# A change to a kernel

A Trainium2 kernel in raw Bass. Each change is traced through the code before it is run; then its result is given, and at the end why.

## The inputs

From the reference program:

~~~python
D_MODEL = 1024
BATCH = 1
SEQ = 1024
DEPTH = 2
DEC_BATCH = 1
DEC_SEQ = 64
PAST_LEN = 1024
CHUNK = 64
D_MIX = D_MODEL
A_WIDTH = D_MIX // 2
A_BLOCKS = 8
A_BLOCK_W = A_WIDTH // A_BLOCKS
CONV_W = 4
LRU_C = 8.0
B_HEAD_DIM = 64
B_WIDTH = D_MIX // 4
B_HEADS = B_WIDTH // B_HEAD_DIM
IDX_HEADS = 8
IDX_DIM = 32
TOPK_MAX = 256
C_HALF = 32
C_HEAD_DIM = 2 * C_HALF
C_WIDTH = D_MIX // 4
C_HEADS = C_WIDTH // C_HEAD_DIM
Q_BLOCK = 128
EPS = 1e-6
IN_SIZES = (A_WIDTH, A_WIDTH, B_WIDTH, B_WIDTH, B_WIDTH, B_WIDTH, IDX_HEADS * IDX_DIM, IDX_DIM, IDX_HEADS,
            C_WIDTH, C_WIDTH, C_WIDTH, C_WIDTH)
D_IN = sum(IN_SIZES)
kernel_name = 'hybrid_rglru_dsa_diffattn_stream_step'
~~~

The reference program's inputs, by name, type and shape:

~~~text
x_prompt: float32 [1, 1024, 1024]
x_sample: float32 [1, 64, 1024]
cache_a_conv: float32 [2, 1, 3, 512]
state_a_h: float32 [2, 1, 512]
cache_b_k: float32 [2, 1, 1024, 4, 64]
cache_b_v: float32 [2, 1, 1024, 4, 64]
cache_b_kidx: float32 [2, 1, 1024, 32]
cache_c_k: float32 [2, 1, 1024, 4, 64]
cache_c_v: float32 [2, 1, 1024, 4, 64]
norm_pre: float32 [2, 1024]
norm_post: float32 [2, 1024]
w_in: float32 [2, 1024, 3368]
w_out: float32 [2, 1024, 1024]
a_conv_w: float32 [2, 4, 512]
a_conv_b: float32 [2, 512]
a_rg_w: float32 [2, 8, 64, 64]
a_rg_b: float32 [2, 512]
a_in_w: float32 [2, 8, 64, 64]
a_in_b: float32 [2, 512]
a_lambda: float32 [2, 512]
c_lam_q1: float32 [2, 32]
c_lam_k1: float32 [2, 32]
c_lam_q2: float32 [2, 32]
c_lam_k2: float32 [2, 32]
c_subln: float32 [2, 64]
~~~

## The kernel

This version passes the check below. Parts that the changes do not touch are left out, as marked.

~~~python
import concourse.bass as bass
from concourse import mybir
from contextlib import ExitStack
DEPTH = 2
P = 128
DM = 1024
KT = DM // P
NPR, NSA = 1024, 64
N = NPR + NSA
NT = 9
SAMPLE = NT - 1
PAST = 1024
AW = 512
AJ = AW // P
TAPS = 4
AXW = (TAPS - 1) + NPR + (TAPS - 1) + NSA
ACW = AXW - (TAPS - 1)
AS0 = NPR + TAPS - 1
HB, DB = 4, 64
HC, DC = 4, 64
CHALF = 32
HI, DI = 8, 32
TOPK = 256
EPS = 1e-6
LRU_C = 8.0
BW = 256
UW = 256
BANK = 512
LOWEST = -3.4028234663852886e38
MASKED = -1e30
UNITS = ["iq", "ik", "ax0", "ax1", "ag0", "ag1", "ck", "cq", "bk", "bq", "bv", "bg", "cv", "cg"]
RING = 2
SIDE = [("iq", 0, 0), ("iq", 1, 0), ("ax0", 0, 0), ("ax0", 1, 0), ("ax0", 0, 1), ("ax0", 1, 1)]
XB = 4
C_CONVW, C_CONVB, C_RB, C_IB, C_LAM, C_BUF, C_H0 = 0, 16, 20, 24, 28, 32, 44
C_GPRE, C_INIT, C_LAMV, C_SUB = 48, 56, 58, 58 + 4 * CHALF
C_N = C_SUB + DC
def rows(t):
    return P if t < SAMPLE else NSA
def width(t):
    return P * (t + 1) if t < SAMPLE else PAST + NSA
def pieces(w):
    return [(c, min(BANK, w - c)) for c in range(0, w, BANK)]
def even_pieces(w):
    n = -(-w // BANK)
    assert w % (2 * n) == 0 or w == PAST + NSA
    return [(c, BANK * i, min(-(-w // n) + -(-w // n) % 2, w - c)) for i, c in
            enumerate(range(0, w, -(-w // n) + -(-w // n) % 2))]
SCORED = [t for t in range(NT) if width(t) > TOPK]
SC0, _at = {}, 0
# ... lines 51 to 53 left out
SCW = _at
IXW = SCW // 2 + N
ORDER = [2, SAMPLE, 3, 0, 1, 4, 5, 6, 7]
BITS = 31
SPLITS = [8, 8, BITS - 16]
FIRST_PROJ = 3
BACKLOG = 4
YTR = 2
def schedule():
# ... lines 63 to 67 left out
    def qk(i):
        return [("qk", i, m) for m in range(2 if units[i][1] == "C" else 1)]
    def some_proj():
        if not waiting:
            return []
        n, q = waiting.pop(0)
        return [("proj", n, q)] + ([("square", n)] if q == 3 else [])
    steps += qk(0)
    for i, (t, kind, h) in enumerate(units):
# ... lines 77 to 79 left out
        fill = []
        if i >= per * (ORDER.index(SAMPLE) + 1) + FIRST_PROJ and (kind == "C" or len(waiting) > BACKLOG):
            fill = some_proj()
        steps += nxt[:1]
# ... lines 84 to 94 left out
        if i % per == YTR and i >= per:
            steps.append(("ytr", i // per - 1))
            waiting += [(i // per - 1, q) for q in range(4)]
    steps.append(("pv", len(units) - 1))
    steps += [("rows", n) for n in finish]
    while waiting:
        f = some_proj()
        steps += f + ([("rows", f[-1][1])] if len(f) > 1 else [])
    steps.append(("ytr", NT - 1))
    waiting += [(NT - 1, q) for q in range(4)]
    while waiting:
        f = some_proj()
        steps += f + ([("rows", f[-1][1])] if len(f) > 1 else [])
    return units, steps
ATT, STEPS = schedule()
SLOTJOBS = [("xt", t) for t in range(NT)] + [("fm", "iq", 0), ("fm", "iq", 1), ("fm", "ik", 0), ("iw",)]
for _t in SCORED:
    SLOTJOBS += [("iqs", _t, 0), ("iqs", _t, 1)] if _t == SCORED[0] else []
    for _h in range(HI):
        SLOTJOBS.append(("ix", _t, _h))
        if _h in (3, 5) and _t != SCORED[-1]:
            SLOTJOBS.append(("iqs", SCORED[SCORED.index(_t) + 1], _h // 4))
SLOTJOBS += [("fm", u, s) for u in UNITS[2:6] for s in range(2)]
SLOTJOBS += [("ga", j, g) for j in range(AJ) for g in range(2)]
SLOTJOBS += [("fm", u, s) for u in UNITS[6:10] for s in range(2)]
TMG = [(0, 4), (4, 8), (8, 9)]
SLOTJOBS += [("tm", u, g) for u in UNITS[10:] for g in range(len(TMG))]
SLOTJOBS += [s for s in STEPS if s[0] == "qk"]
SLOT = {k: n for n, k in enumerate(SLOTJOBS)}
UNIT_END = {u: ("fm", u, 1) for u in UNITS[:10]} | {u: ("tm", u, 2) for u in UNITS[10:]} | {"ik": ("iw",)}
MAPS = [s for s in STEPS if s[0] == "qk"]
TJOB = {k: n for n, k in enumerate([s for s in STEPS if s[0] in ("tr", "ytr")])}
def groups_of(i):
    return -(-(-(-width(ATT[i][0]) // P)) // 4)
def build(nc, x0, w_in, acst, gate_w, npost, w_out, ckT, kidxT, vcache,
          y, o_k, o_ik, o_v, o_conv, o_h):
    f32, bf16, i32, u16 = mybir.dt.float32, mybir.dt.bfloat16, mybir.dt.int32, mybir.dt.uint16
    ALU = mybir.AluOpType
    ACT = mybir.ActivationFunctionType
    X = mybir.AxisListType.X
    ctx = ExitStack()
    with ctx:
        f32r = mybir.dt.float32r
        room = [nc.sbuf_base]
        def region(name, cols):
            at = (room[0] + 31) // 32 * 32
            room[0] = at + 4 * cols
            return nc.alloc_sbuf_tensor_at(name, [P, cols], f32, offset=at), at
        def rounded(name, cols, at):
            return nc.alloc_sbuf_tensor_at(name, [P, cols], f32r, offset=at)
        def sb(name, cols, dt=f32):
            at = (room[0] + 31) // 32 * 32
            room[0] = at + cols * (2 if dt == bf16 else 4)
            return nc.alloc_sbuf_tensor_at(name, [P, cols], dt, offset=at)
# ... lines 149 to 169 left out
        xnT = r_xn[:, :].rearrange("p (k n) -> p k n", k=KT)
# ... lines 171 to 181 left out
        ac = [r_vg[:, j * ACW:(j + 1) * ACW] for j in range(AJ)]
        tw = [r_vg[:, (AJ + j) * ACW:(AJ + j + 1) * ACW] for j in range(AJ)]
        tall = r_vg[:, AJ * ACW:2 * AJ * ACW]
        ax = [r_ax[:, j * AXW:(j + 1) * AXW] for j in range(AJ)]
# ... lines 186 to 209 left out
        wg = r_res[:, :].rearrange("p (j g n) -> p j g n", j=AJ, g=2)
# ... lines 211 to 233 left out
        ps = ctx.enter_context(nc.psum_tensor("ps", [P, 8 * BANK], f32))
# ... lines 235 to 238 left out
        SEMS = []
        def sem(name):
            s = ctx.enter_context(nc.semaphore(name))
            SEMS.append(s)
            return s
# ... lines 244 to 246 left out
        side_filled, side_drained = sem("side_filled"), sem("side_drained")
# ... lines 248 to 250 left out
        cst_in, wg_zero, wg_in = sem("cst_in"), sem("wg_zero"), sem("wg_in")
# ... lines 252 to 256 left out
        conv_done, cvl_done = sem("conv_done"), sem("cvl_done")
# ... lines 258 to 263 left out
        m2_ready, root_ready = sem("m2_ready"), sem("root_ready")
# ... lines 265 to 275 left out
        setup = ctx.enter_context(nc.semaphore("setup"))
        copied = [ctx.enter_context(nc.semaphore("copied%d" % t)) for t in range(NT)]
        with nc.Block() as block:
            @block.sync
            def _(sp):
                for t in range(NT):
                    sp.dma_start(y[P * t:P * t + rows(t), :], x0[P * t:P * t + rows(t), :]).then_inc(copied[t], 16)
# ... lines 283 to 301 left out
            def _(pool):
                nc.gpsimd.memset(ident[:, :], 0.0).then_inc(setup, 1)
                nc.gpsimd.memset(diagm[:, :], 0.0).then_inc(setup, 1)
                nc.gpsimd.memset(mhalf[:, :], -0.5)
                nc.gpsimd.memset(chunk[:, :], 0.0).then_inc(setup, 1)
                pool.wait_ge(setup, 3)
                nc.gpsimd.memset(chunk[0:64, 64:128], 1.0)
                nc.gpsimd.affine_select(out=ident[:, :], in_=ident[:, :], compare_op=ALU.not_equal, fill=1.0,
                                        base=0, pattern=[[-1, P]], channel_multiplier=1).then_inc(setup, 1)
                nc.gpsimd.affine_select(out=diagm[:, :], in_=diagm[:, :], compare_op=ALU.not_equal, fill=MASKED,
                                        base=0, pattern=[[-1, P]], channel_multiplier=1)
        def side_bank(job):
            n = SIDE.index(job)
            return ps[:, (6 + n % 2) * BANK:(7 + n % 2) * BANK]
        def on_slot(key, w=3 * BANK, r=P):
            slot = slot_ap[SLOT[key] % 2][0:r, :]
            if key[0] == "qk" and ATT[key[1]][0] != SAMPLE and SLOT[key] % 2:
                slot = slot[:, BANK:]
            return slot[:, 0:min(w, slot.shape[1])]
        def wait_filled(eng, key):
            n = SLOT[key]
            eng.wait_ge(filled[n % 2], n // 2 + 1)
        def wait_drained(eng, key):
            n = SLOT[key]
            eng.wait_ge(drained[n % 2], n // 2 + 1)
        def drains(ins, key):
            return ins.then_inc(drained[SLOT[key] % 2], 1)
        def tokens_ready(eng):
            wait_drained(eng, ("tm", UNITS[-1], 1))
            wait_drained(eng, ("tm", UNITS[-1], 2))
        def sample_v(kt, kind, h):
            col = {"B": 0, "C": 2}[kind] * BW + DB * h
            if kt < PAST // P:
                return vc[:, kt, (0 if kind == "B" else BW) + DB * h:(0 if kind == "B" else BW) + DB * (h + 1)], P
            return vg[0:NSA, SAMPLE, col:col + DB], NSA
# ... lines 337 to 368 left out
        def divide(dve, i, link):
# ... lines 370 to 373 left out
            if n >= 2 and kind == "C" and h == 0:
                dve.wait_ge(t_filled, TJOB[("ytr", n - 2)] + 1)
            if kind == "C" and h == 0 and n >= 1:
                dve.wait_ge(y_ready, 2 * n - 1)
            col = (BW if kind == "C" else 0) + DC * h
# ... lines 379 to 385 left out
        with nc.Fori(0, DEPTH) as layer:
            with nc.Block() as block:
                @block.sync
                def _(sp):
                    def load_x(t):
                        r0 = P * t
                        if t >= XB:
                            sp.wait_ge(xs_ready, t - XB + 1)
                        sp.wait_ge(copied[t], 16)
                        sp.dma_start(xt[t % XB][0:rows(t), :], y[r0:r0 + rows(t), :]).then_inc(x_in[t % XB], 16)
                    def load_unit(u):
                        if u >= RING:
                            wait_filled(sp, UNIT_END[UNITS[u - RING]])
                        sp.dma_start(ring[u % RING], w_in[layer, u]).then_inc(w_ready[u % RING], 16)
                    load_x(0)
                    sp.dma_start(cst[:, :], acst[layer]).then_inc(cst_in, 16)
                    for t in range(1, NT):
                        load_x(t)
                        if t == XB - 1:
                            load_unit(0)
                    load_unit(1)
# ... lines 407 to 409 left out
                    for half in range(2):
                        hp = slice(64 * half, 64 * half + 64)
                        sp.dma_start(wg[hp, :, :, 64 * half:64 * half + 64], gate_w[layer, half])\
                          .then_inc(wg_in, 16)
                    sp.dma_start(gpost[:, :], npost[layer]).then_inc(gpost_in, 16)
                    load_unit(2)
                    sp.wait_ge(ikf_ready, 1)
                    sp.dma_start(o_ik[layer], ikf[0:DI, :]).then_inc(ik_stored, 16)
                    for u in range(3, len(UNITS)):
                        load_unit(u)
                    wait_filled(sp, UNIT_END[UNITS[-1]])
                    sp.dma_start(kTc, ckT[layer]).then_inc(kc_in, 16)
                    sp.dma_start(vc, vcache[layer]).then_inc(kc_in, 16)
# ... lines 423 to 425 left out
                    sp.dma_start(o_h[layer], sm[:, 184:192]).then_inc(stored, 16)
                    wait_drained(sp, ("fm", "bk", 0))
                    wait_drained(sp, ("fm", "bk", 1))
                    sp.dma_start(o_k[layer, :, 0:2, :], qk[:, 4:6, :]).then_inc(stored, 16)
                    sp.dma_start(o_k[layer, :, 2:4, :], qk[:, 0:2, :]).then_inc(stored, 16)
                    tokens_ready(sp)
                    for n, c in enumerate((0, 2)):
                        sp.dma_start(o_v[layer, n, 0:NPR].rearrange("(t p) n -> p t n", p=P),
                                     vg[:, 0:SAMPLE, c * BW:(c + 1) * BW]).then_inc(stored, 16)
                        sp.dma_start(o_v[layer, n, NPR:N], vg[0:NSA, SAMPLE, c * BW:(c + 1) * BW]).then_inc(stored, 16)
                    last = max(i for i, (t, _, _) in enumerate(ATT) if t == SAMPLE)
                    def finish(n):
                        t = ORDER[n]
                        r, r0 = rows(t), P * t
                        if n >= 1:
                            sp.wait_ge(res_ready, n)
                        sp.dma_start(xres[0:r, :], y[r0:r0 + r, :]).then_inc(xres_in, 16)
                    def store(n):
                        t = ORDER[n]
                        r, r0 = rows(t), P * t
                        sp.wait_ge(res_ready, n + 1)
                        sp.dma_start(y[r0:r0 + r, :], res[0:r, :]).then_inc(y_stored, 16)
# ... lines 448 to 458 left out
                def _(pool):
                    steps = [0]
                    def link(ins):
                        steps[0] += 1
                        ins.then_inc(pool_step, 1)
                        pool.wait_ge(pool_step, steps[0])
# ... lines 465 to 473 left out
                    link(nc.gpsimd.tensor_scalar(sub2[:, :], cst[:, C_SUB:C_SUB + DC],
                                                 cst[:, C_INIT + 1:C_INIT + 2], None, ALU.mult))
                    wait_drained(pool, ("fm", "ax1", 0))
                    wait_drained(pool, ("fm", "ax1", 1))
                    for j in range(AJ):
                        nc.gpsimd.tensor_copy(cvl[:, j, 0, :], ax[j][:, NPR:NPR + 3])
                        ins = nc.gpsimd.tensor_copy(cvl[:, j, 1, :], ax[j][:, AXW - 3:AXW])
                    ins.then_inc(cvl_done, 1)
                    for j in range(AJ):
                        wait_drained(pool, ("ga", j, 1))
                        nc.gpsimd.tensor_tensor(ac[j], ac[j], tw[2 * (j % 2) + 1], ALU.mult).then_inc(gx_done, 1)
                        q = ax[j][:, 0:ACW]
                        pool.wait_ge(tanh_ready, j + 1)
# ... lines 487 to 489 left out
                    pool.wait_ge(gx_done, AJ)
                    pool.wait_ge(root_ready, 1)
                    for j in range(AJ):
                        nc.gpsimd.tensor_tensor(ac[j], ac[j], tw[j], ALU.mult).then_inc(u_ready, 1)
                    for j in range(AJ):
                        pool.wait_ge(h_ready, 2 * j + 2)
                        if j == 0:
                            wait_drained(pool, ("fm", "ag1", 0))
                            wait_drained(pool, ("fm", "ag1", 1))
                        nc.gpsimd.tensor_tensor(ag[:, j, 0:NPR], ag[:, j, 0:NPR], tw[j][:, 0:NPR], ALU.mult)
                        nc.gpsimd.tensor_tensor(ag[:, j, NPR:N], ag[:, j, NPR:N], tw[j][:, AS0:ACW],
                                                ALU.mult).then_inc(ya_ready, 1)
                    pool.wait_ge(sel_ready, len(SCORED))
                    nc.gpsimd.memset(qpc, 0.0)
                    nc.gpsimd.memset(qpb, 0.0).then_inc(qp_zero, 1)
# ... lines 505 to 507 left out
                    def pad_c(n):
                        t, r = ORDER[n], rows(ORDER[n])
                        if n:
                            wait_filled(pool, ("qk", 8 * n - 5, 1))
                        for g in range(4):
                            rg = slice(CHALF * g, CHALF * (g + 1))
                            ins = nc.gpsimd.tensor_copy(qpc[rg, g // 2, g % 2, :, 0:r],
                                                        qk[rg, QK0["cq"]:QK0["cq"] + 2, P * t:P * t + r])
                            if g < 3:
                                link(ins)
                        ins.then_inc(qc_ready, 1)
                        pool.wait_ge(qc_ready, n + 1)
                    def pad_b(n):
                        t, r = ORDER[n], rows(ORDER[n])
                        if n:
                            wait_filled(pool, ("qk", 8 * n - 1, 0))
                        for g in range(2):
                            rg = slice(DB * g, DB * (g + 1))
                            ins = nc.gpsimd.tensor_copy(qpb[rg, g, :, 0:r],
                                                        qk[rg, QK0["bq"]:QK0["bq"] + 2, P * t:P * t + r])
                            if g < 1:
                                link(ins)
                        ins.then_inc(qb_ready, 1)
                        pool.wait_ge(qb_ready, n + 1)
# ... lines 532 to 579 left out
                def _(act):
# ... lines 581 to 590 left out
                    act.wait_ge(sp_e, 1)
                    nc.scalar.activation(spt[:, 1, :], spt[:, 0, :], ACT.Exp, scale=-1.0).then_inc(sp_e, 1)
                    def evac_fm(u, s):
                        key = ("fm", u, s)
                        wait_filled(act, key)
                        src = on_slot(key, N)
                        if u == "iq":
                            act.wait_ge(side_filled, SIDE.index((u, s, 0)) + 1)
                            nc.scalar.activation(iq3[0][:, s, 0:BANK], side_bank((u, s, 0)), ACT.Copy)
                            nc.scalar.activation(iq3[0][:, s, BANK:N], src[:, BANK:N], ACT.Copy).then_inc(high_ready, 1)
                            return
                        if u == "ik":
                            nc.scalar.activation(ikf[0:DI, :], src[0:DI, :], ACT.Copy).then_inc(ikf_ready, 1)
                            nc.scalar.activation(iks[:, :], src, ACT.Copy).then_inc(high_ready, 1)
                            return
                        if u[:2] == "ax":
                            j = 2 * int(u[2]) + s
                            if (u, s, 0) not in SIDE:
                                nc.scalar.activation(ax[j][:, 3:3 + NPR], src[:, 0:NPR], ACT.Copy)
                            drains(nc.scalar.activation(ax[j][:, AXW - NSA:AXW], src[:, NPR:N], ACT.Copy), key)
                            return
                        elif u[:2] == "ag":
                            j = 2 * int(u[2]) + s
                            ins = nc.scalar.activation(ag[:, j, :], src, ACT.Silu)
                        else:
                            scale = {"cq": CHALF ** -0.5, "bq": DB ** -0.5}.get(u, 1.0)
                            ins = nc.scalar.activation(qk[:, QK0[u] + s, :], src, ACT.Copy, scale=scale)
                        drains(ins, key)
                    wait_drained(act, ("xt", NT - 2))
                    wait_drained(act, ("xt", NT - 1))
                    evac_fm("iq", 0)
                    evac_fm("iq", 1)
                    evac_fm("ik", 0)
                    wait_filled(act, ("iw",))
                    nc.scalar.activation(sm[:, 32:32 + SAMPLE * HI], on_slot(("iw",), SAMPLE * HI), ACT.Copy)
                    drains(nc.scalar.activation(sm[0:NSA, 32 + SAMPLE * HI:32 + NT * HI],
                                                on_slot(("iw",), NT * HI)[0:NSA, SAMPLE * HI:NT * HI], ACT.Copy),
                           ("iw",))
                    n = 0
                    def side_out(job):
                        u, s, p = job
                        act.wait_ge(side_filled, SIDE.index(job) + 1)
                        c0 = TAPS - 1 + BANK * p
                        nc.scalar.activation(ax[2 * int(u[2]) + s][:, c0:c0 + BANK], side_bank(job), ACT.Copy)\
                          .then_inc(side_drained, 1)
                    def stack_out(t, half):
                        key = ("iqs", t, half)
                        r = rows(t)
                        wait_filled(act, key)
                        if t in SCORED[2:] and half == 0:
                            wait_filled(act, ("ix", SCORED[SCORED.index(t) - 2], HI - 1))
                        src = on_slot(key).rearrange("p (g n) -> p g n", g=3)[:, 0:2, 0:2 * r]\
                            .rearrange("p g (c n) -> p g c n", c=2)
                        drains(nc.scalar.activation(iqs4[SCORED.index(t) % 2][:, 2 * half:2 * half + 2, :, 0:r], src,
                                                    ACT.Copy), key)
                    for t in SCORED:
                        if t == SCORED[0]:
                            stack_out(t, 0)
                            stack_out(t, 1)
                        for h in range(HI):
# ... lines 651 to 655 left out
                            pcs = even_pieces(w)
                            cn = pcs[0][2]
                            same = sum(1 for z in pcs if z[2] == cn)
                            src = on_slot(key, 3 * BANK, r).rearrange("p (b n) -> p b n", b=3)[:, 0:same, 0:cn]
                            dst = rl[n % 2][0:r, 0:same * cn].rearrange("p (b n) -> p b n", b=same)
                            scale = (DI ** -0.5) * (HI ** -0.5)
                            ins = nc.scalar.activation(dst, src, ACT.Relu, scale=scale)
                            if same < len(pcs):
                                c0, b0, cn = pcs[-1]
                                ins = nc.scalar.activation(rl[n % 2][0:r, c0:w], on_slot(key, b0 + cn, r)[:, b0:],
                                                           ACT.Relu, scale=scale)
                            drains(ins, key)
                            n += 1
                            if n % KT == 1 and n > 1 and 2 + n // KT <= len(SIDE):
                                side_out(SIDE[1 + n // KT])
                            if h in (3, 5) and t != SCORED[-1]:
                                stack_out(SCORED[SCORED.index(t) + 1], h // 4)
                    assert 2 + n // KT > len(SIDE)
                    for u in UNITS[2:6]:
                        for s in range(2):
                            evac_fm(u, s)
                    for j in range(AJ):
                        b = 2 * (j % 2)
                        for g, dst in enumerate((tw[b], tw[b + 1])):
                            key = ("ga", j, g)
                            if j >= 2:
                                act.wait_ge(decay_done if g == 0 else gx_done, j - 1)
                            wait_filled(act, key)
                            bias = cst[:, (C_RB, C_IB)[g] + j:(C_RB, C_IB)[g] + j + 1]
                            drains(nc.scalar.activation(dst, on_slot(key, ACW), ACT.Sigmoid, bias=bias), key)
                        if j == 0:
                            act.wait_ge(sp_ready, 1)
                        wait_drained(act, ("ga", j, 0))
                        if j == 0:
                            act.wait_ge(cvl_done, 1)
                        act.wait_ge(conv_done, j + 1)
                        nc.scalar.activation(ax[j][:, 0:ACW], tw[b], ACT.Exp, scale=nsp8[:, j:j + 1]).then_inc(ez_ready, 1)
                        act.wait_ge(ez_ready, j + 1)
                        nc.scalar.activation(tw[b], tw[b], ACT.Tanh, scale=sp4[:, j:j + 1]).then_inc(tanh_ready, 1)
                    for u in UNITS[6:8]:
                        for s in range(2):
                            evac_fm(u, s)
                    act.wait_ge(m2_ready, AJ)
                    nc.scalar.activation(tall, tall, ACT.Sqrt, scale=-1.0).then_inc(root_ready, 1)
                    for u in UNITS[8:10]:
                        for s in range(2):
                            evac_fm(u, s)
                    for u in UNITS[10:]:
                        for g, (t0, t1) in enumerate(TMG):
                            key = ("tm", u, g)
                            wait_filled(act, key)
                            if u == UNITS[10] and g == 0:
                                act.wait_ge(ya_ready, AJ)
                                act.wait_ge(hl_ready, 1)
                            r = rows(t0)
                            c = VG0[u] * BW
                            src = on_slot(key, (t1 - t0) * BW, r).rearrange("p (t n) -> p t n", n=BW)
                            fn = ACT.Silu if u[1] == "g" else ACT.Copy
                            drains(nc.scalar.activation(vg[0:r, t0:t1, c:c + BW], src, fn), key)
                    act.wait_ge(sel_ready, len(SCORED))
                    nmap = 0
                    for s in STEPS:
# ... lines 718 to 733 left out
                        elif s[0] == "ytr":
# ... lines 735 to 738 left out
                            src = tbank.rearrange("p (c n) -> p c n", c=4)[:, :, 0:r]
                            nc.scalar.activation(yTb[:, :, P * t:P * t + r], src, ACT.Copy).then_inc(t_drained, 1)
                        elif s[0] == "square":
                            n = s[1]
# ... lines 743 to 751 left out
                def _(dve):
                    steps = [0]
                    def link(ins):
                        steps[0] += 1
                        ins.then_inc(dve_step, 1)
                        dve.wait_ge(dve_step, steps[0])
# ... lines 758 to 765 left out
                    lam = cst[:, C_LAM:C_LAM + AJ]
                    vec.scalar_tensor_tensor(spt[:, 0, :], lam, -1.0, lam, ALU.mult, ALU.max).then_inc(sp_e, 1)
                    def scale_x(t):
                        r = rows(t)
                        dve.wait_ge(rs_ready, t + 1)
                        if t >= XB:
                            wait_filled(dve, ("xt", t - XB))
                        vec.tensor_scalar(xs[t % XB][0:r, :], xt[t % XB][0:r, :], rsx[0:r, t:t + 1], None,
                                          ALU.mult).then_inc(xs_ready, 1)
# ... lines 775 to 806 left out
                    for n, (u, c) in enumerate((("iq", 0), ("iq", 1), ("ik", 0))):
# ... lines 808 to 810 left out
                        if u == "iq":
                            high = iq3[0][:, c, :].bitcast(f32)
                            vec.tensor_tensor(iq3[1][:, c, 0:BANK], side_bank((u, c, 0)), high[:, 0:BANK],
                                              ALU.subtract).then_inc(side_drained, 1)
                            ins = vec.tensor_tensor(iq3[1][:, c, BANK:N], src[:, BANK:N], high[:, BANK:N],
                                                    ALU.subtract)
# ... lines 817 to 844 left out
                    def count(bound, last_inc):
                        for c, t in enumerate(SCORED):
                            b = bound if isinstance(bound, float) else bound[0:rows(t), c:c + 1]
                            ins = vec.tensor_scalar(unsel[t][0:rows(t), :], sc[t][0:rows(t), :], b, None,
                                                    ALU.is_ge, ALU.add, accum_out=cnt[0:rows(t), c:c + 1])
                        return ins
# ... lines 851 to 857 left out
                    def search(rounds):
                        base = steps[0]
                        per = 4
                        with dve.Fori(0, rounds) as i:
                            vec.scalar_tensor_tensor(cb, v, bitv, smask, ALU.bitwise_or, ALU.bitwise_xor)\
                               .then_inc(dve_step, 1)
                            dve.wait_ge(dve_step, i * per + (base + 1))
                            count(cb.bitcast(f32), None).then_inc(dve_step, 1)
                            dve.wait_ge(dve_step, i * per + (base + 2))
                            vec.tensor_scalar(kb, cnt, float(TOPK), bitf, ALU.is_ge, ALU.mult).then_inc(dve_step, 1)
                            dve.wait_ge(dve_step, i * per + (base + 3))
                            vec.tensor_tensor(v, v, kb, ALU.bitwise_or)
                            vec.tensor_scalar(bitv, bitf, 0.5, None, ALU.mult)
                            vec.tensor_scalar(bitf, bitf, 0.5, None, ALU.mult).then_inc(dve_step, 1)
                            dve.wait_ge(dve_step, i * per + (base + 4))
                        steps[0] = base + per * rounds
                    search(SPLITS[0])
                    dve.wait_ge(pads, 1)
                    for j in range(AJ):
                        wait_drained(dve, ("fm", "ax%d" % (j // 2), j % 2))
                        if j == 0:
                            dve.wait_ge(side_drained, len(SIDE))
                        wcol = [cst[:, C_CONVW + AJ * k + j:C_CONVW + AJ * k + j + 1] for k in range(TAPS)]
                        link(vec.tensor_scalar(ac[j], ax[j][:, 0:ACW], wcol[0], cst[:, C_CONVB + j:C_CONVB + j + 1],
                                               ALU.mult, ALU.add))
                        for k in range(1, TAPS):
                            ins = vec.scalar_tensor_tensor(ac[j], ax[j][:, k:k + ACW], wcol[k], ac[j], ALU.mult, ALU.add)
                            if k < TAPS - 1:
                                link(ins)
                        ins.then_inc(conv_done, 1)
                    search(SPLITS[1])
                    dve.wait_ge(decay_done, AJ)
                    dve.wait_ge(gx_done, AJ)
                    for j in range(AJ):
                        q = ax[j][:, 0:ACW]
                        vec.scalar_tensor_tensor(tw[j], q, -2.0, q, ALU.add, ALU.mult).then_inc(m2_ready, 1)
                    for j in range(AJ):
                        q = ax[j][:, 0:ACW]
                        ins = vec.tensor_scalar(q, q, -1.0, 1.0, ALU.mult, ALU.add)
                    link(ins)
                    for j in range(AJ):
                        a = ax[j][:, 0:ACW]
                        dve.wait_ge(u_ready, j + 1)
                        vec.tensor_tensor_scan(tw[j][:, 0:NPR], a[:, 0:NPR], ac[j][:, 0:NPR], 0.0, ALU.mult, ALU.add)\
# ... lines 902 to 932 left out
                    for s in STEPS:
# ... lines 934 to 956 left out
                        elif s[0] == "rows":
# ... lines 958 to 964 left out
                            vec.scalar_tensor_tensor(res2[0:r, :, :], mixb[0:r, :, :],
                                                            rso[0:r, n % 2:n % 2 + 1], gpost2[0:r, :, :],
                                                     ALU.mult, ALU.mult).then_inc(mix_drained, 1)
                @block.tensor
                def _(pe):
                    def wait_free(key):
                        n = SLOT[key]
                        if n >= 2:
                            pe.wait_ge(drained[n % 2], n // 2)
                    def fills(ins, key):
                        ins.then_inc(filled[SLOT[key] % 2], 1)
                    def unit_in(u):
                        n = UNITS.index(u)
                        pe.wait_ge(w_ready[n % RING], 16 * (n // RING + 1))
                        return ring[n % RING]
                    def side_step(step):
                        job, k = SIDE[step // KT], step % KT
                        u, s, p = job
                        w = ring[UNITS.index(u) % RING]
                        if k == 0:
                            unit_in(u)
                            if step // KT >= 2:
                                pe.wait_ge(side_drained, step // KT - 1)
                        ins = nc.tensor.matmul(side_bank(job), w[:, k, P * s:P * (s + 1)],
                                               xnT[:, k, BANK * p:BANK * (p + 1)], start=(k == 0), stop=(k == KT - 1))
                        if k == KT - 1:
                            ins.then_inc(side_filled, 1)
                    nside = 0
                    for t in range(NT):
                        r = rows(t)
                        key = ("xt", t)
                        wait_free(key)
                        pe.wait_ge(xs_ready, t + 1)
                        for k in range(KT):
                            ins = nc.tensor.transpose(on_slot(key)[:, P * k:P * k + r], xs[t % XB][0:r, P * k:P * (k + 1)],
                                                      ident[0:r, 0:r])
                        fills(ins, key)
                        if t >= 4:
                            if t == 4:
                                wait_drained(pe, ("xt", 2))
                                wait_drained(pe, ("xt", 3))
                            for _ in range(3 if t < SAMPLE else 2 * KT - nside):
                                side_step(nside)
                                nside += 1
                    def channels(u, s):
                        key = ("fm", u, s)
                        w = unit_in(u)
                        wait_free(key)
                        for c0, cn in pieces(N):
                            if (u, s, c0 // BANK) in SIDE:
                                continue
                            for k in range(KT):
                                ins = nc.tensor.matmul(on_slot(key)[:, c0:c0 + cn], w[:, k, P * s:P * (s + 1)],
                                                       xnT[:, k, c0:c0 + cn], start=(k == 0), stop=(k == KT - 1))
                        fills(ins, key)
                    wait_drained(pe, ("xt", NT - 2))
                    wait_drained(pe, ("xt", NT - 1))
                    channels("iq", 0)
                    channels("iq", 1)
                    channels("ik", 0)
                    w = unit_in("ik")
                    wait_free(("iw",))
                    for t in range(NT):
                        for k in range(KT):
                            ins = nc.tensor.matmul(on_slot(("iw",))[0:rows(t), HI * t:HI * (t + 1)],
                                                   xnT[:, k, P * t:P * t + rows(t)], w[:, k, P:P + HI],
                                                   start=(k == 0), stop=(k == KT - 1))
                    fills(ins, ("iw",))
                    def stack(t, half):
                        key = ("iqs", t, half)
                        r = rows(t)
                        wait_free(key)
                        for g in (2 * half, 2 * half + 1):
                            rg = slice(DI * g, DI * (g + 1))
                            b0 = BANK * (g % 2)
                            for n, m in enumerate((selh, sell)):
                                ins = nc.tensor.matmul(on_slot(key)[:, b0:b0 + 2 * r], m[rg, :],
                                                       iq3[n][rg, :, P * t:P * t + r], start=(n == 0), stop=(n == 1))
                        fills(ins, key)
                    pe.wait_ge(setup, 14)
                    for key in (("fm", "iq", 0), ("fm", "iq", 1), ("fm", "ik", 0)):
                        wait_drained(pe, key)
                    pe.wait_ge(kc_low, 1)
                    for t in SCORED:
# ... lines 1049 to 1054 left out
                        for h in range(HI):
                            key = ("ix", t, h)
                            wait_free(key)
                            q = iqs4[SCORED.index(t) % 2][:, h % 4, h // 4, :]
                            for c0, b0, cn in even_pieces(w):
                                parts = [(c0, cn)]
                                if t == SAMPLE and c0 < PAST < c0 + cn:
                                    parts = [(c0, PAST - c0), (PAST, c0 + cn - PAST)]
                                for k0, kn in parts:
                                    if t < SAMPLE:
                                        keys = iks[:, k0:k0 + kn]
                                    elif k0 < PAST:
                                        keys = ikcs[:, k0:k0 + kn]
                                    else:
                                        keys = iks[:, NPR + k0 - PAST:NPR + k0 - PAST + kn]
                                    o = b0 + k0 - c0
                                    ins = nc.tensor.matmul(on_slot(key)[:, o:o + kn], q, keys, start=True, stop=True)
                            fills(ins, key)
                            if nside < KT * len(SIDE):
                                side_step(nside)
                                nside += 1
                            if h in (3, 5) and t != SCORED[-1]:
                                stack(SCORED[SCORED.index(t) + 1], h // 4)
                    while nside < KT * len(SIDE):
                        side_step(nside)
                        nside += 1
                    for u in UNITS[2:6]:
                        channels(u, 0)
                        channels(u, 1)
                    pe.wait_ge(wg_in, 32)
                    for j in range(AJ):
                        pe.wait_ge(conv_done, j + 1)
                        for g in range(2):
                            key = ("ga", j, g)
                            wait_free(key)
                            for c0, cn in pieces(ACW):
                                ins = nc.tensor.matmul(on_slot(key)[:, c0:c0 + cn], wg[:, j, g, :],
                                                       ac[j][:, c0:c0 + cn], start=True, stop=True)
                            fills(ins, key)
                    for u in UNITS[6:10]:
                        channels(u, 0)
                        channels(u, 1)
                    for u in UNITS[10:]:
                        w = unit_in(u)
                        for g, (t0, t1) in enumerate(TMG):
                            key = ("tm", u, g)
                            wait_free(key)
                            for t in range(t0, t1):
                                for k in range(KT):
                                    ins = nc.tensor.matmul(
                                        on_slot(key)[0:rows(t), BW * (t - t0):BW * (t - t0 + 1)],
                                        xnT[:, k, P * t:P * t + rows(t)], w[:, k, :], start=(k == 0), stop=(k == KT - 1))
                            fills(ins, key)
                    tokens_ready(pe)
                    pe.wait_ge(side_drained, len(SIDE))
                    nqk = 0
                    seen_sample = False
                    for s in STEPS:
                        if s[0] == "qk":
# ... lines 1114 to 1128 left out
                            if masked is not None:
                                pe.wait_ge(sel_ready, SCORED.index(t) + 1)
                            parts = pieces(w)
                            if t < SAMPLE and masked is None:
# ... lines 1133 to 1217 left out
def kernel(x_prompt, x_sample, cache_a_conv, state_a_h, cache_b_k, cache_b_v, cache_b_kidx, cache_c_k, cache_c_v,
# ... lines 1219 to 1224 left out
    L = DEPTH
# ... lines 1226 to 1233 left out
    def cols(name):
        a, n = col[name]
        return w[..., a:a + n]
# ... lines 1237 to 1243 left out
    w_units = np.stack(units, axis=1)
    def channels(a, n):
        return np.asarray(a).reshape(L, n, AJ, P).transpose(0, 3, 1, 2)
    buf = np.asarray(cache_a_conv).reshape(L, 3, AJ, P).transpose(0, 3, 2, 1)
# ... lines 1248 to 1258 left out
    def heads_first(a):
        return np.asarray(a).reshape(L, PAST, 2, P).transpose(0, 3, 2, 1)
# ... lines 1261 to 1276 left out
    args = [nc.dram_tensor(n, a.shape, mybir.dt.float32, kind="ExternalInput").ap() for n, a in arrays.items()]
    args += [nc.dram_tensor(n, s, mybir.dt.float32, kind="ExternalOutput").ap() for n, s in outs.items()]
# ... lines 1279 to 1287 left out
    def group(g):
        s = slice(0, NPR) if g == 0 else slice(NPR, N)
        return [c(o_conv[g]), c(o_h[g]), c(o_k[0][:, None, s]), c(o_v[0][:, None, s]), c(o_ik[:, None, s]),
                c(o_k[1][:, None, s]), c(o_v[1][:, None, s])]
    return tuple([c(y[None, 0:NPR]), c(y[None, NPR:N])] + group(0) + group(1))
~~~

## The check

Each version is built for the chip and then run in the instruction-level simulator with its race detector on. The run must end, and the outputs must be finite and agree with the reference within bounds. A version can fail by a data race, a semaphore race, a deadlock, NaN or inf, wrong values, a read of memory that it has not written, or a refusal by the build. The simulator fills memory that was never written with NaN and refuses most reads of bytes that still belong to an earlier tile.

## Change 1, to the kernel above

~~~diff
--- before.py
+++ after.py
@@ -30,7 +30,12 @@
 MASKED = -1e30
 UNITS = ["iq", "ik", "ax0", "ax1", "ag0", "ag1", "ck", "cq", "bk", "bq", "bv", "bg", "cv", "cg"]
 RING = 2
-SIDE = [("iq", 0, 0), ("iq", 1, 0), ("ax0", 0, 0), ("ax0", 1, 0), ("ax0", 0, 1), ("ax0", 1, 1)]
+SIDE = [("iq", 0, 0), ("iq", 1, 0)] + [("ax0", s, p) for p in range(3) for s in range(2)]
+SIDE += [("ax1", s, p) for p in range(2) for s in range(2)]
+SIDE_STEPS = [(m, k, k + 1) for m, j in enumerate(SIDE) if j[2] < 2 for k in range(8)]
+SIDE_STEPS += [(m, 0, 8) for m, j in enumerate(SIDE) if j[2] == 2]
+SIDE_STEPS.sort()
+SIDE_LAST = [max(n for n, z in enumerate(SIDE_STEPS) if z[0] == m) for m in range(len(SIDE))]
 XB = 4
 C_CONVW, C_CONVB, C_RB, C_IB, C_LAM, C_BUF, C_H0 = 0, 16, 20, 24, 28, 32, 44
 C_GPRE, C_INIT, C_LAMV, C_SUB = 48, 56, 58, 58 + 4 * CHALF
@@ -114,9 +119,11 @@
         SLOTJOBS.append(("ix", _t, _h))
         if _h in (3, 5) and _t != SCORED[-1]:
             SLOTJOBS.append(("iqs", SCORED[SCORED.index(_t) + 1], _h // 4))
-SLOTJOBS += [("fm", u, s) for u in UNITS[2:6] for s in range(2)]
-SLOTJOBS += [("ga", j, g) for j in range(AJ) for g in range(2)]
-SLOTJOBS += [("fm", u, s) for u in UNITS[6:10] for s in range(2)]
+MIDDLE = [("fm", u, s) for u in UNITS[3:6] for s in range(2)]
+for _j in range(AJ):
+    MIDDLE += [("ga", _j, 0), ("ga", _j, 1), ("fm", ("ck", "cq")[_j // 2], _j % 2)]
+MIDDLE += [("fm", u, s) for u in UNITS[8:10] for s in range(2)]
+SLOTJOBS += MIDDLE
 TMG = [(0, 4), (4, 8), (8, 9)]
 SLOTJOBS += [("tm", u, g) for u in UNITS[10:] for g in range(len(TMG))]
 SLOTJOBS += [s for s in STEPS if s[0] == "qk"]
@@ -394,7 +401,9 @@
                         sp.wait_ge(copied[t], 16)
                         sp.dma_start(xt[t % XB][0:rows(t), :], y[r0:r0 + rows(t), :]).then_inc(x_in[t % XB], 16)
                     def load_unit(u):
-                        if u >= RING:
+                        if u >= RING and UNITS[u - RING] == "ax0":
+                            sp.wait_ge(side_filled, SIDE.index(("ax0", 1, 2)) + 1)
+                        elif u >= RING:
                             wait_filled(sp, UNIT_END[UNITS[u - RING]])
                         sp.dma_start(ring[u % RING], w_in[layer, u]).then_inc(w_ready[u % RING], 16)
                     load_x(0)
@@ -605,8 +614,6 @@
                             return
                         if u[:2] == "ax":
                             j = 2 * int(u[2]) + s
-                            if (u, s, 0) not in SIDE:
-                                nc.scalar.activation(ax[j][:, 3:3 + NPR], src[:, 0:NPR], ACT.Copy)
                             drains(nc.scalar.activation(ax[j][:, AXW - NSA:AXW], src[:, NPR:N], ACT.Copy), key)
                             return
                         elif u[:2] == "ag":
@@ -630,9 +637,13 @@
                     def side_out(job):
                         u, s, p = job
                         act.wait_ge(side_filled, SIDE.index(job) + 1)
-                        c0 = TAPS - 1 + BANK * p
-                        nc.scalar.activation(ax[2 * int(u[2]) + s][:, c0:c0 + BANK], side_bank(job), ACT.Copy)\
+                        c0, cn = (TAPS - 1 + BANK * p, BANK) if p < 2 else (AXW - NSA, NSA)
+                        nc.scalar.activation(ax[2 * int(u[2]) + s][:, c0:c0 + cn], side_bank(job)[:, 0:cn], ACT.Copy)\
                           .then_inc(side_drained, 1)
+                    first_step = 2 * KT + SAMPLE
+                    for m in range(2, len(SIDE)):
+                        if SIDE_LAST[m] < first_step:
+                            side_out(SIDE[m])
                     def stack_out(t, half):
                         key = ("iqs", t, half)
                         r = rows(t)
@@ -666,15 +677,14 @@
                                                            ACT.Relu, scale=scale)
                             drains(ins, key)
                             n += 1
-                            if n % KT == 1 and n > 1 and 2 + n // KT <= len(SIDE):
-                                side_out(SIDE[1 + n // KT])
+                            if first_step + n - 2 in SIDE_LAST:
+                                side_out(SIDE[SIDE_LAST.index(first_step + n - 2)])
                             if h in (3, 5) and t != SCORED[-1]:
                                 stack_out(SCORED[SCORED.index(t) + 1], h // 4)
-                    assert 2 + n // KT > len(SIDE)
-                    for u in UNITS[2:6]:
-                        for s in range(2):
-                            evac_fm(u, s)
-                    for j in range(AJ):
+                    for m in range(len(SIDE)):
+                        if SIDE_LAST[m] >= first_step + n - 1:
+                            side_out(SIDE[m])
+                    def gates(j):
                         b = 2 * (j % 2)
                         for g, dst in enumerate((tw[b], tw[b + 1])):
                             key = ("ga", j, g)
@@ -692,14 +702,14 @@
                         nc.scalar.activation(ax[j][:, 0:ACW], tw[b], ACT.Exp, scale=nsp8[:, j:j + 1]).then_inc(ez_ready, 1)
                         act.wait_ge(ez_ready, j + 1)
                         nc.scalar.activation(tw[b], tw[b], ACT.Tanh, scale=sp4[:, j:j + 1]).then_inc(tanh_ready, 1)
-                    for u in UNITS[6:8]:
-                        for s in range(2):
-                            evac_fm(u, s)
-                    act.wait_ge(m2_ready, AJ)
-                    nc.scalar.activation(tall, tall, ACT.Sqrt, scale=-1.0).then_inc(root_ready, 1)
-                    for u in UNITS[8:10]:
-                        for s in range(2):
-                            evac_fm(u, s)
+                    for key in MIDDLE:
+                        if key == ("fm", "bk", 0):
+                            act.wait_ge(m2_ready, AJ)
+                            nc.scalar.activation(tall, tall, ACT.Sqrt, scale=-1.0).then_inc(root_ready, 1)
+                        if key[0] == "fm":
+                            evac_fm(key[1], key[2])
+                        elif key[2] == 0:
+                            gates(key[1])
                     for u in UNITS[10:]:
                         for g, (t0, t1) in enumerate(TMG):
                             key = ("tm", u, g)
@@ -874,8 +884,9 @@
                     search(SPLITS[0])
                     dve.wait_ge(pads, 1)
                     for j in range(AJ):
-                        wait_drained(dve, ("fm", "ax%d" % (j // 2), j % 2))
-                        if j == 0:
+                        if j >= 2:
+                            wait_drained(dve, ("fm", "ax1", j % 2))
+                        else:
                             dve.wait_ge(side_drained, len(SIDE))
                         wcol = [cst[:, C_CONVW + AJ * k + j:C_CONVW + AJ * k + j + 1] for k in range(TAPS)]
                         link(vec.tensor_scalar(ac[j], ax[j][:, 0:ACW], wcol[0], cst[:, C_CONVB + j:C_CONVB + j + 1],
@@ -978,16 +989,18 @@
                         pe.wait_ge(w_ready[n % RING], 16 * (n // RING + 1))
                         return ring[n % RING]
                     def side_step(step):
-                        job, k = SIDE[step // KT], step % KT
-                        u, s, p = job
+                        m, k0, k1 = SIDE_STEPS[step]
+                        u, s, p = SIDE[m]
                         w = ring[UNITS.index(u) % RING]
-                        if k == 0:
+                        if k0 == 0:
                             unit_in(u)
-                            if step // KT >= 2:
-                                pe.wait_ge(side_drained, step // KT - 1)
-                        ins = nc.tensor.matmul(side_bank(job), w[:, k, P * s:P * (s + 1)],
-                                               xnT[:, k, BANK * p:BANK * (p + 1)], start=(k == 0), stop=(k == KT - 1))
-                        if k == KT - 1:
+                            if m >= 2:
+                                pe.wait_ge(side_drained, m - 1)
+                        cn = min(BANK, N - BANK * p)
+                        for k in range(k0, k1):
+                            ins = nc.tensor.matmul(side_bank(SIDE[m])[:, 0:cn], w[:, k, P * s:P * (s + 1)],
+                                                   xnT[:, k, BANK * p:BANK * p + cn], start=(k == 0), stop=(k == KT - 1))
+                        if k1 == KT:
                             ins.then_inc(side_filled, 1)
                     nside = 0
                     for t in range(NT):
@@ -1029,6 +1042,9 @@
                             ins = nc.tensor.matmul(on_slot(("iw",))[0:rows(t), HI * t:HI * (t + 1)],
                                                    xnT[:, k, P * t:P * t + rows(t)], w[:, k, P:P + HI],
                                                    start=(k == 0), stop=(k == KT - 1))
+                        if t < SAMPLE:
+                            side_step(nside)
+                            nside += 1
                     fills(ins, ("iw",))
                     def stack(t, half):
                         key = ("iqs", t, half)
@@ -1070,30 +1086,28 @@
                                     o = b0 + k0 - c0
                                     ins = nc.tensor.matmul(on_slot(key)[:, o:o + kn], q, keys, start=True, stop=True)
                             fills(ins, key)
-                            if nside < KT * len(SIDE):
+                            if nside < len(SIDE_STEPS):
                                 side_step(nside)
                                 nside += 1
                             if h in (3, 5) and t != SCORED[-1]:
                                 stack(SCORED[SCORED.index(t) + 1], h // 4)
-                    while nside < KT * len(SIDE):
+                    while nside < len(SIDE_STEPS):
                         side_step(nside)
                         nside += 1
-                    for u in UNITS[2:6]:
-                        channels(u, 0)
-                        channels(u, 1)
-                    pe.wait_ge(wg_in, 32)
-                    for j in range(AJ):
-                        pe.wait_ge(conv_done, j + 1)
-                        for g in range(2):
-                            key = ("ga", j, g)
-                            wait_free(key)
-                            for c0, cn in pieces(ACW):
-                                ins = nc.tensor.matmul(on_slot(key)[:, c0:c0 + cn], wg[:, j, g, :],
-                                                       ac[j][:, c0:c0 + cn], start=True, stop=True)
-                            fills(ins, key)
-                    for u in UNITS[6:10]:
-                        channels(u, 0)
-                        channels(u, 1)
+                    for key in MIDDLE:
+                        if key[0] == "fm":
+                            channels(key[1], key[2])
+                            continue
+                        j, g = key[1:]
+                        if j == 0 and g == 0:
+                            pe.wait_ge(wg_in, 32)
+                        if g == 0:
+                            pe.wait_ge(conv_done, j + 1)
+                        wait_free(key)
+                        for c0, cn in pieces(ACW):
+                            ins = nc.tensor.matmul(on_slot(key)[:, c0:c0 + cn], wg[:, j, g, :],
+                                                   ac[j][:, c0:c0 + cn], start=True, stop=True)
+                        fills(ins, key)
                     for u in UNITS[10:]:
                         w = unit_in(u)
                         for g, (t0, t1) in enumerate(TMG):
~~~

### Trace

1. Hunks in order.
- `SIDE` grows from 6 to 12 jobs. `SIDE_STEPS` and `SIDE_LAST` are new.
- `SLOTJOBS` gets `MIDDLE`: no `("fm","ax0",s)` jobs, and gates interleaved with ck/cq.
- `load_unit` for ag0 (ring 0) waits `side_filled`.
- `evac_fm` loses the wide ax copy.
- `side_out` gains a narrow p=2 form. `first_step` and an early loop of `side_out` are added.
- The in-loop trigger of `side_out` is rewritten and a tail loop added. The gates become `gates(j)`, and ACT walks `MIDDLE`.
- The DVE conv waits change for `side_drained` and ax1.
- `side_step` is table driven (banks 6 and 7), eight steps are placed in the iw loop, the limits change, and PE walks `MIDDLE`.

2. Tables by hand. Indices m: 0 and 1 iq; 2 (ax0,0,0); 3 (ax0,1,0); 4 (ax0,0,1); 5 (ax0,1,1); 6 (ax0,0,2); 7 (ax0,1,2); 8 to 11 ax1. Jobs with p<2 give 8 steps and p=2 gives one. m=0..5 take steps 0..47, m=6 takes 48, m=7 takes 49, and m=8..11 take 50..81. `SIDE_LAST` = [7,15,23,31,39,47,48,49,57,65,73,81], with 82 steps in total.

3. PE placement. The xt loop runs 12 steps for t=4..7 and `2 * KT - nside` = 4 at t=8, so 0..15. The iw loop runs 16..23, which is all of m=2. `SCORED` is tiles 2..8, so there are 56 ix jobs, and ix job i (from 0) is followed by step 24+i, up to 79. The `while` runs 80 and 81. All steps are issued once.

4. Does step 16 hang inside iw? It needs `w_ready[0]` at 32; `load_unit(2)` waits for fm iq 1 filled, already issued by PE. It also needs `side_drained` at 1, which DVE raises after iq 0. No part of either waits for iw, as far as the printed lines show. The iw groups are complete before each side step and lie in another bank, so `start` there clears no bits of bank 6. No hang here.

5. Ring lifetime. Does ag0 overwrite ax0's weights too early? `sp.wait_ge(side_filled, SIDE.index(("ax0", 1, 2)) + 1)` waits 8, raised by step 49, the last reader of ax0. ax1 (unit 3, ring 1) waits for iw filled, and m=8 calls `unit_in` for it. The missing key `("fm","ax0",1)` remains in `UNIT_END`, but the branch never looks it up in `SLOT`. Closed by that branch.

6. ACT side. `first_step = 2 * KT + SAMPLE` = 24. The early loop tests `SIDE_LAST[m] < first_step`: only m=2 (23) passes, so `side_out(SIDE[2])` runs once. In the ix loop `n += 1` comes first, then `if first_step + n - 2 in SIDE_LAST`. First trip, n=1: 24+1-2 = 23, which is in the list at index 2. So does `side_out(SIDE[2])` run a second time? Nothing between the two excludes it: `n = 0` is set before the first tile and no printed line marks a job as done. It runs twice. The rest: n=9 gives m=3 (31), n=17 m=4 (39), n=25 m=5 (47), n=26 m=6 (48), n=27 m=7 (49), n=35, 43, 51 give m=8, 9, 10. The tail takes m with 81 >= 79, so m=11. The total on `side_drained` is 2 from DVE plus 11 from ACT = 13, not 12.

7. Sequence of `side_drained`: iq0→1, iq1→2, m2→3, m2 again→4, m3→5, m4→6, m5→7, m6→8. PE waits `side_drained >= m - 1` before starting job m, meaning job m-2 drained. From m=5 on the count is one ahead, so the wait proves only that m-3 is drained. Can another order protect the bank? The slot semaphores are the other candidate.

8. m=4: step 32, after ix 8. The wait is 3, met by the first m2 copy. The second m2 read of bank 6 follows ix 0's drain on ACT. PE had to pass `wait_free` for ix 8, which needs a later ix drained by ACT, after that read. ACT is strict FIFO. That one is ordered.

9. m=5: step 40, after ix 16. The wait 4 is already met by the duplicate. The m=3 read is at n=9, just after ix 8 was drained; PE had passed drains of about ix 14. Ordered. m=6: step 48, after ix 24; m=4's read is at n=17, also long before. Ordered.

10. m=7: step 49, after ix 25, writes bank 7 columns 0..63 with `start`. The previous content of bank 7 is m=5. ACT reads it in `side_out(SIDE[5])` at n=25, after the Relu drain of ix 24. PE's wait is 6, met by m4's drain (n=17). Slots: ix 24 is h=0 and ix 25 is h=1 of the fourth tile (t=5); the job two before ix 25 is ix 23, since past the first tile's own pair iqs jobs come only after h=3 and h=5. `wait_free` for ix 25 thus proves ix 23 drained and nothing about ix 24 or the copy after it. So PE may write bank 7 while ACT has yet to read m=5 or is reading it. `side_out` waits only for `side_filled` >= 6, which looks backward. No other wait lies between.

11. m=8: step 50, after ix 26, bank 6. The wait 7 is met by m5, while m=6 is read at n=26, after ix 25. `wait_free` for ix 26 proves ix 24 drained only. It is a second unordered pair. With the count one lower, the waits would have required m5 and m6 drained, so the duplicate is the whole cause. Bank 7 on the same quadrants from PE write and ACT read is also what the Trainium skill, on PSUM, names a bank collision, with wrong read data possible.

12. m=9 (step 58, after ix 34) waits 8; m7's read at n=27 is covered by slot drains. Later jobs are 8 steps apart and likewise covered.

13. DVE conv: `dve.wait_ge(side_drained, len(SIDE))` is met at 12, before m11. Job 11 fills ax[3] only; j=3 waits for fm ax1 1, drained by ACT after the tail `side_out`. For j=0 and 1 the ax0 copies are counted well before 12. Closed by `wait_drained(dve, ("fm", "ax1", j % 2))`.

14. `MIDDLE`: ACT handles ga j 0 and ga j 1 in `gates(j)`, then the fm, in PE's slot order. PE's `conv_done` wait is kept at g=0 and `wg_in` before the first. Unit 8 waits for ck s=1 filled, which comes before cq. Sqrt before bk 0 waits `m2_ready`, which needs all four gates, all earlier on ACT. No cycle in the printed lines. Whether qk rows alias a live buffer rests on left-out lines and is not judged.

15. Weighing. Every loop terminates and operands are legal: the p=2 side matmul has 64 columns and `cn` bounds both sides. The duplicated `side_out(SIDE[2])` is certain from constants. It lets PE start m=7 in bank 7 with nothing ordering it after ACT's read of m=5, and m=8 in bank 6 against m=6. Wrong values in ax0 could follow, but the unordered accesses come first. The forecast is a data race on PSUM bank 7.

Verdict before the run: it fails with a data race (chance of passing: 4 in 100).

### Result

The version failed with a data race.

~~~text
PsumBankConflict: PSUM bank conflict (core 0): Activation READ(ps) and the earlier PE WRITE(ps) both use PSUM bank 7, partitions 0-31, and nothing orders them: the earlier instruction is PE instruction #326 and engine Activation is only synchronized with PE instructions through #314.
Prior Instruction I-3776 :  PE Matmult out=[dt.float32@ps_set+3584:[[4096, 128], [1, 64]]] in=[dt.float32@r_xn_49_set+2112:[[8704, 128], [1, 64]], dt.float32@r_w_56_set+384:[[4096, 128], [1, 128]]] start_tensor_calc=False stop_tensor_calc=False tile_size=(128, 128) tile_position=(0, 0) 
Current Instruction I-948 : ACT Activation wait:S[side_filled]>=6 out=[dt.float32@r_ax_52_set+1609:[[4376, 128], [1, 512]]] in=[dt.float32@ps_set+3584:[[4096, 128], [1, 512]], 0, 1, 0] func=ActivationFunctionType.Copy  update:S[side_drained]++1
~~~

## Trying a fix

Step 10 found this pair: the Activation read waiting `side_filled` >= 6 is job 5's, and PE #326, 64 columns into bank 7, is job 7's first matmul, beyond #314. The repeated copy of step 6 must go; guarding the loop's trigger keeps the early drain.

~~~diff
--- before.py
+++ after.py
@@ -678,5 +678,5 @@
                             drains(ins, key)
                             n += 1
-                            if first_step + n - 2 in SIDE_LAST:
+                            if n > 1 and first_step + n - 2 in SIDE_LAST:
                                 side_out(SIDE[SIDE_LAST.index(first_step + n - 2)])
                             if h in (3, 5) and t != SCORED[-1]:
~~~

Job 2 is now copied only by the early loop, so `side_drained` ends at 12. Before job m the wait for m - 1 then proves job m - 2 drained, which closes bank 7 for job 7 and bank 6 for job 8. The conv wait for 12 now includes job 11, issued in the tail without needing DVE's conv. The remaining risk is `MIDDLE` storing ck and cq earlier, where left-out buffer layouts could hide another overlap. Chance of passing: 82 in 100.

The patched version passed the check.

By the constants the guard gives job 2 one copy, and the run reported no unordered pair after it; the patched version was not run on a chip. It cures the fault and gives up nothing of the change. By the same count, bounding the early loop by `first_step - 1` would also leave job 2 one copy, after the first ix job. "job 7's first matmul" is false: offset 2112 = 1088 + 1024 and `start_tensor_calc=False` make #326 its k=1 matmul. The worry over left-out buffer layouts did not show.

## Why change 1 failed

A counted wait stands for particular jobs only if each job makes the number of increments that the count assumes, here one. The Trainium skill's page on PSUM gives the rest: two engines on one bank and quadrant need an order. Before the change the sole `side_out` trigger, with its `n > 1`, copied jobs 2 to 5 once each. On a chip an overlap would give collision errors and wrong reads; even without one, job 7 can overwrite 64 columns before they are copied.

The trace in hindsight. The trace's forecast was right. Step 6 decided it, and steps 7 and 10 carried it to the pair in the message; all three hold on a recount. Step 11's second pair, job 8 against the copy of job 6, follows from the same duplicate. The patched version does not have it, since the wait for 7 then means job 6 is copied. Its passing run also agrees, in the simulator, with the steps on the ring and `MIDDLE`. It does not test step 13's case of a count that reaches 12 before job 11, since with one copy per job the twelfth increment is job 11's own. Step 14 left the placement of the qk rows open because those lines are left out.

To carry over. When a count hands buffers back and the jobs that raise it are issued from several loops split by index bounds, evaluate each bound at the seam and count the increments per job. One duplicate lets every later wait on that count pass one job early, and the fault surfaces only where no other order covers the gap, as here where short jobs bring reuse close.
